# A change to a kernel

A Trainium2 kernel in Tile for eight cores. Each change is traced through the code before it is run; then its result is given, and at the end why.

## The inputs

From the reference program:

~~~python
D_MODEL = 2048
BATCH = 1
SEQ = 512
DEPTH = 1
CHUNK = 64
EPS = 1e-6
A_HEADS = 8
A_HEAD_DIM = 128
A_WIDTH = A_HEADS * A_HEAD_DIM
B_HEADS = 8
B_HEAD_DIM = 128
B_WIDTH = B_HEADS * B_HEAD_DIM
Q_RANK = 512
KV_RANK = 256
IDX_HEADS = 16
IDX_DIM = 128
TOPK_MAX = 256
Q_BLOCK = 128
REL_BUCKETS = 32
REL_MAX_DIST = 128
SPLIT_SIZES = (A_WIDTH, A_WIDTH, A_WIDTH, A_WIDTH,
               Q_RANK, KV_RANK, IDX_DIM, IDX_HEADS, B_WIDTH,
               D_MODEL, D_MODEL)
SPLIT_POINTS = tuple(sum(SPLIT_SIZES[:i + 1]) for i in range(len(SPLIT_SIZES) - 1))
IN_WIDTH = sum(SPLIT_SIZES)
kernel_name = 'hgrn2_dsa_gated_hybrid_block'
F32 = jnp.float32
_drawn_inputs = setup_float32
def setup_float32(seed: int = 0) -> dict:
    key = jax.random.key(0)
    ks = jax.random.split(key, 20)
    nrm = lambda k, shape, scale: jax.random.normal(k, shape, F32) * scale
    return {
        'x': nrm(ks[0], (BATCH, SEQ, D_MODEL), 1.0),
        'norm_w': 1.0 + nrm(ks[1], (DEPTH, D_MODEL), 0.02),
        'w_in': nrm(ks[2], (DEPTH, D_MODEL, IN_WIDTH), D_MODEL ** -0.5),
        'lb_table': nrm(ks[3], (DEPTH + 1, A_WIDTH), 0.1),
        'gnorm_a': 1.0 + nrm(ks[4], (DEPTH, A_HEAD_DIM), 0.02),
        'q_norm_w': 1.0 + nrm(ks[5], (DEPTH, Q_RANK), 0.02),
        'kv_norm_w': 1.0 + nrm(ks[6], (DEPTH, KV_RANK), 0.02),
        'w_uq': nrm(ks[7], (DEPTH, Q_RANK, B_WIDTH), Q_RANK ** -0.5),
        'w_qidx': nrm(ks[8], (DEPTH, Q_RANK, IDX_HEADS * IDX_DIM), Q_RANK ** -0.5),
        'w_ukv': nrm(ks[9], (DEPTH, KV_RANK, 2 * B_WIDTH), KV_RANK ** -0.5),
        'kidx_norm_w': 1.0 + nrm(ks[10], (DEPTH, IDX_DIM), 0.02),
        'kidx_norm_b': nrm(ks[11], (DEPTH, IDX_DIM), 0.02),
        'w_pa': nrm(ks[12], (DEPTH, A_WIDTH, D_MODEL), A_WIDTH ** -0.5),
        'w_pb': nrm(ks[13], (DEPTH, B_WIDTH, D_MODEL), B_WIDTH ** -0.5),
        'w_out': nrm(ks[14], (DEPTH, D_MODEL, D_MODEL), D_MODEL ** -0.5),
        'rel_bias': nrm(ks[15], (REL_BUCKETS, B_HEADS), 0.5),
        'final_norm_w': 1.0 + nrm(ks[16], (D_MODEL,), 0.02),
    }
def setup_float32(seed=0):
    import zlib
    import numpy as np
    out = dict(_drawn_inputs(seed))
    spreads = {}
    factors = {'norm_w': 4.827,
     'lb_table': 8.0,
     'gnorm_a': 8.0,
     'q_norm_w': 8.0,
     'kv_norm_w': 8.0,
     'kidx_norm_w': 8.0,
     'kidx_norm_b': 8.0,
     'rel_bias': 3.052,
     'final_norm_w': 2.902}
    for name, (base, spread) in spreads.items():
        noise = np.random.default_rng([zlib.crc32(name.encode()), seed]).standard_normal(out[name].shape)
        drawn = base * np.exp(spread * noise) if base else spread * noise
        out[name] = __import__('jax').numpy.asarray(drawn.astype(out[name].dtype))
    for name, factor in factors.items():
        out[name] = (out[name] * factor).astype(out[name].dtype)
    return out
def setup_inputs():
    return {k: jnp.asarray(v).astype(jnp.bfloat16) for k, v in setup_float32(0).items()}
~~~

## The kernel

This version passes the check below. Parts that the changes do not touch are left out, as marked.

~~~python
import math
import numpy as np
import ml_dtypes
from concourse import mybir, bass
from concourse.libnrt import PhysicalAddress, get_dma_mask_from_physical, logical_to_physical_core_id
F32 = mybir.dt.float32
F32R = mybir.dt.float32r
BF = mybir.dt.bfloat16
I32 = mybir.dt.int32
U16 = mybir.dt.uint16
ALU = mybir.AluOpType
ACT = mybir.ActivationFunctionType
# ... lines 13 to 61 left out
def kernel(tc, ins, outs):
# ... lines 63 to 75 left out
    def at(t, fn):
        plan.append((t, len(plan), fn))
    with tc.sbuf_pool(name="wp", bufs=12) as wp, tc.sbuf_pool(name="cst", bufs=1) as cst, \
# ... lines 79 to 125 left out
        wc = []
        L = {}
        def load_main(off, nm):
            t = W([128, 16, 128], nm)
            load(t[:], w_in[0, :, bass.ds(pid * 128 + off, 128)].rearrange("(k p) f -> p k f", p=128))
            L[nm] = t
        def load_m(off, nm, hs=(0, 1)):
            L.setdefault(nm, [])
            for hf in hs:
                t = W([128, 8, 256], f"{nm}{hf}")
                L["last"] = load(t[:], w_in[0, 1024 * hf:1024 * (hf + 1), bass.ds(pid * 256 + off, 256)].rearrange("(k p) f -> p k f", p=128))
                L[nm].append(t)
        def load_wc(i):
# ... lines 139 to 146 stand in the diff
                for lo, n, src in VROWS[1:]:
                    if lo >= 25:
                        src = src[bass.ds(pid * 128, 128)]
                    nc.sync.dma_start(out=vrow[lo:lo + n, :], in_=src.rearrange("(k p) -> k p", p=128))
        nw = cst.tile([128, 16], F32, name="nw")
        vf = cst.tile([128, 11], F32, name="vf")
        nhalf = cst.tile([128, 4], F32, name="nhalf")
        V.memset(nhalf[:], -0.5)
        sdiv = cst.tile([64, 3], F32, name="sdiv")
        V.memset(sdiv[:, 0:1], 1.0 / 512)
        V.memset(sdiv[:, 1:2], 1.0 / 256)
        V.memset(sdiv[:, 2:3], 1.0 / 128)
# ... lines 159 to 170 stand in the diff
                L["wqi"].append(t)
            load_main(0, "w_q")
            pen2 = cst.tile([128, 256], F32, name="pen2")
            inv = cst.tile([128, 512], BF, name="inv")
            for hf in range(2):
                nc.sync.dma_start(out=pen2[64 * hf:64 * hf + 64, :], in_=d_pen[bass.ds(pid, 1), 256 * hf:256 * hf + 256].to_broadcast([64, 256]))
            nc.sync.dma_start(out=inv[:], in_=d_inv[bass.ds(pid, 1), :].to_broadcast([128, 512]))
            L["pen2"], L["inv"] = pen2, inv
            oneh = cst.tile([32, 576], BF, name="oneh")
            nc.sync.dma_start(out=oneh[:], in_=d_onehot[bass.ds(pid, 1), :, :].rearrange("o b u -> (o b) u"))
            rb = cst.tile([32, 8], BF, name="rb")
            nc.sync.dma_start(out=rb[:], in_=ins["rel_bias"][:, :])
            L["oneh"], L["rb"] = oneh, rb
            masks = cst.tile([128, 6, 32], U16, name="masks")
            nc.sync.dma_start(out=masks[:], in_=d_mask[:, :, :])
            L["masks"] = masks
            L["wukv"] = []
            for k in range(2):
                t = cst.tile([128, 2048], BF, name=f"wukv{k}")
                load(t[:], ins["w_ukv"][0, 128 * k:128 * (k + 1), :])
                L["wukv"].append(t)
            L["wuq"] = []
            for k in range(2):
                t = W([128, 2, 1024], f"wuq{k}")
                load(t[:], ins["w_uq"][0, 256 * k:256 * (k + 1), :].rearrange("(k p) f -> p k f", p=128))
                L["wuq"].append(t)
# ... lines 197 to 205 stand in the diff
                L[nm] = t
        def loads5():
            L["wo"] = []
            for k in range(2):
                t = W([128, 8, 256], f"wo{k}")
                load(t[:], ins["w_out"][0, 1024 * k:1024 * (k + 1), :].rearrange("(k p) f -> p k f", p=128))
                L["wo"].append(t)
            xc = sb.tile([128, 4, 256], BF, name="xc")
            nc.sync.dma_start(out=xc[:], in_=ins["x"][0, :, bass.ds(pid * 256, 256)].rearrange("(b p) f -> p b f", p=128))
            fnw = cst.tile([128, 256], BF, name="fnw")
            nc.sync.dma_start(out=fnw[:], in_=ins["final_norm_w"][:].partition_broadcast(128))
            L["xc"], L["fnw"] = xc, fnw
        def rsqrt(o, v, P, n):
            G.tensor_tensor(out=o, in0=v, in1=nhalf[0:P, 0:n], op=ALU.pow)
        with tc.collective(replica_groups=ALL8, shared_outs=[kall[:], ckall[:], hTh[0][:], hTh[1][:], yy[:], bgT[:], mah[0][:], mah[1][:], zsall[0][:], zsall[1][:]], sems=13) as cc:
# ... lines 221 to 226 left out
            HL = sb.tile([128, 16, 2, 64], BF, name="HL", tag="T4b")
# ... lines 228 to 256 left out
            S.copy(HL[:, 8:16, 0, :], xw[:, 8:16, :])
            for hf in range(2):
                ks = slice(8 * hf, 8 * hf + 8)
                hl_op = V.tensor_tensor(out=HL[:, ks, 1, :], in0=xw[:, ks, :], in1=HL[:, ks, 0, :], op=ALU.subtract)
                if hf == 0:
                    L["hT_trig"] = hl_op.ins
            em = sb.tile([64, 1], F32, name="em")
            V.tensor_scalar(out=em[:], in0=mse[:], scalar1=EPS, scalar2=None, op0=ALU.mult)
            c1 = bank(pb, "c1")
            c2 = bank(pb, "c2")
            def cmm(k):
                l = HL[:, k, :, :]
# ... lines 269 to 275 stand in the diff
            V.tensor_copy(vf[:], vp[:, 16:27])
            V.tensor_scalar(out=vf[:, 8:9], in0=vf[:, 8:9], scalar1=0.5, scalar2=None, op0=ALU.mult)
            V.tensor_tensor(out=lbd[:, 0:1], in0=vf[:, 9:10], in1=vf[:, 10:11], op=ALU.subtract)
            S.activation(out=lbd[:, 1:2], in_=lbd[:, 0:1], func=ACT.Sigmoid)
            S.activation(out=lbd[:, 2:3], in_=lbd[:, 0:1], func=ACT.Sigmoid, scale=-1.0)
            loads2()
            sma = L["sma"] = sb.tile([128, 2, 512], F32, name="sma", tag="T4a")
            aps = [bank(pm, f"sma{j}") for j in range(2)]
            def ma_mm(j, k0, k1):
                for k in range(k0, k1):
                    T.matmul(aps[j][:], L["w_ma"][k // 8][:, k % 8, 128 * j:128 * j + 128], hTv[k // 8][:, :, k % 8, :], start=(k == 0), stop=(k == 15))
                if k1 == 16:
# ... lines 288 to 304 stand in the diff
                    def go():
                        if i == 0:
                            st["ps"] = bank(pm, nm)
                        for k in range(16 * i // n, 16 * (i + 1) // n):
                            T.matmul(st["ps"][:], wget(k), hTv[k // 8][:, :, k % 8, :], start=(k == 0), stop=(k == 15))
                        if i == n - 1:
                            post(st["ps"])
                    return go
                for i in range(n):
                    at(t0 + dt * i, step(i))
            def m_gate(t0, nm, dst, wn, dts=(0.53, 0.53)):
                def post(j):
                    def go(ps):
                        if j == 0 and nm not in L:
                            L[nm] = sb.tile([128, 2, 512], F32, name=nm, tag=dst)
                        S.activation(out=L[nm][:, j, :], in_=ps[:], func=ACT.Tanh, scale=0.5)
                    return go
                for j in range(2):
                    main_T(t0[j], nm, lambda k, j=j: L[wn][k // 8][:, k % 8, 128 * j:128 * j + 128], post(j), dt=dts[j])
# ... lines 324 to 336 left out
            def cnorm():
# ... lines 338 to 355 left out
            def ctransk():
# ... lines 357 to 363 left out
                bcast(0, kall[:], khl[:].rearrange("p a t -> p (a t)"))
                L["tk"] = tk
            def ctransq():
                tk = L["tk"]
                tq = bank(pt, "tq")
                for k in range(4):
                    T.transpose(tq[:, 64 * k:64 * k + 64], c_sb[:, 128 * k:128 * k + 128], ident[0:64, 0:64])
                V.tensor_tensor(out=cq32[:], in0=tq[:, 0:256].rearrange("p (a t) -> p a t", a=4), in1=vf[:, 0:4].unsqueeze(2).to_broadcast([128, 4, 64]), op=ALU.mult)
                V.tensor_copy(cqh[:, 0], cq32[:])
                V.tensor_tensor(out=cqh[:, 1], in0=cq32[:], in1=cqh[:, 0], op=ALU.subtract)
                V.tensor_tensor(out=ck[:], in0=tk[:, 64:192].rearrange("p (a t) -> p a t", a=2), in1=vf[:, 4:6].unsqueeze(2).to_broadcast([128, 2, 64]), op=ALU.mult)
                bcast(1, ckall[:], ck[:].rearrange("p a t -> p (a t)"))
# ... lines 376 to 384 stand in the diff
                        L["qi"] = sb.tile([128, 2, 16, 64], BF, name="qi", tag="T4e")
                    qi = L["qi"]
                    ps = bank(pb, f"qi{qd}")
                    for h in range(4):
                        n = 0
                        for k in range(4):
                            for a in range(2):
                                T.matmul(ps[:, 64 * h:64 * h + 64], L["wqi"][qd][:, k, 128 * h:128 * h + 128], cqh[:, a, k, :], start=(n == 0), stop=(n == 7))
                                n += 1
                    psv = ps[:, 0:256].rearrange("p (h t) -> p h t", h=4)
                    S.copy(qi[:, 0, 4 * qd:4 * qd + 4, :], psv)
                    V.tensor_tensor(out=qi[:, 1, 4 * qd:4 * qd + 4, :], in0=psv, in1=qi[:, 0, 4 * qd:4 * qd + 4, :], op=ALU.subtract)
                return go
            def score(i):
                def go():
                    qi = L["qi"]
                    ps = bank(pb, f"sc{i}")
                    for n, (a, b) in enumerate(((0, 0), (0, 1), (1, 0))):
                        T.matmul(ps[:], qi[:, a, 2 * i:2 * i + 2, :], kav[:, :, b, :], start=(n == 0), stop=(n == 2))
                    if i == 0:
                        L["acc"] = sb.tile([128, 512], F32, name="acc", tag="T2a")
                    acc = L["acc"]
                    if i == 0:
                        V.tensor_scalar(out=acc[:], in0=ps[:], scalar1=0.0, scalar2=wsel[:, i:i + 1], op0=ALU.max, op1=ALU.mult)
                    else:
                        rl = rot.tile([128, 512], F32, name="rl", tag="r2k", bufs=2)
# ... lines 411 to 420 stand in the diff
            oth = sb.tile([128, 128], F32, name="oth")
            thr = sb.tile([128, 1], F32, name="thr")
            selm = sb.tile([128, 512], BF, name="selm")
            def foldf():
                ps = bank(pb, "fold")
                T.matmul(ps[:], fold, L["acc"][:], start=True, stop=True)
                L["fold"] = ps
                V.tensor_tensor(out=sk[0:64, :], in0=ps[0:64, 0:256], in1=L["pen2"][0:64, :], op=ALU.add)
                V.tensor_tensor(out=sk[64:128, :], in0=ps[64:128, 256:512], in1=L["pen2"][64:128, :], op=ALU.add)
            def rnd(it):
                def go():
                    cur = sk if it == 0 else wk
                    V.max(m8[:, 8 * it:8 * it + 8], cur[:])
                    if it < 15:
                        V.match_replace(wk[:], m8[:, 8 * it:8 * it + 8], cur[:], 2 * NEG)
                return go
            def thresh():
                V.tensor_copy(oth[0:64, :], m8[64:128, :])
                V.tensor_copy(oth[64:128, :], m8[0:64, :])
                rev = bass.AP(oth[:].tensor, oth[:].offset + 127, [list(oth[:].ap[0]), [-1, 128]])
# ... lines 441 to 448 stand in the diff
            TE = TK + RD * 16
            TA = TE + 1.2
            at(TE, thresh)
            cum = sb.tile([128, 512], F32, name="cum")
            kA = sb.tile([128, 512], BF, name="kA", tag="mt0")
            qA = sb.tile([128, 512], BF, name="qA", tag="mt1")
            vA = sb.tile([128, 4, 128], BF, name="vA")
            A256 = sb.tile([128, 2, 256], BF, name="A256")
            A128 = sb.tile([128, 2, 128], BF, name="A128")
            Ad = sb.tile([128, 4, 128], BF, name="Ad")
            def post_f(ps):
                sg = sb.tile([128, 512], F32, name="sg", tag="a2", bufs=2)
                S.activation(out=sg[:], in_=ps[:], func=ACT.Sigmoid)
                L["sg"] = sg
            def post_f2():
                f = sb.tile([128, 512], F32, name="f", tag="a2", bufs=2)
                V.tensor_scalar(out=f[:], in0=L["sg"][:], scalar1=lbd[:, 2:3], scalar2=lbd[:, 1:2], op0=ALU.mult, op1=ALU.add)
                lf = sb.tile([128, 512], F32, name="lf", tag="a2", bufs=2)
                S.activation(out=lf[:], in_=f[:], func=ACT.Ln)
                S.activation(out=lbd[:, 3:4], in_=lbd[:, 0:1], func=ACT.Tanh)
                L["f"], L["lf"] = f, lf
            def post_f3():
                V.tensor_scalar(out=kA[:], in0=L["f"][:], scalar1=-1.0, scalar2=1.0, op0=ALU.mult, op1=ALU.add)
# ... lines 472 to 485 stand in the diff
                        L["vps"] = bank(pm, "m_i")
                    vps = L["vps"]
                    for k in range(16):
                        for a in range(2):
                            T.matmul(vps[64 * a:64 * a + 64, 128 * b:128 * b + 128], hTv[k // 8][:, 2 * b + a, k % 8, :], L["w_i"][:, k, :], start=(k == 0), stop=(k == 15))
                    if b == 3:
# ... lines 492 to 498 stand in the diff
                    bp = bank(pt, f"bp{a}")
                    T.matmul(bp[0:8, 0:n], L["rb"][:], L["oneh"][:, lo:lo + n], start=True, stop=True)
                    S.copy(bv[:, lo:lo + n], bp[0:8, 0:n])
                d_bv = dr.tile([8, 576], BF, name="d_bv")
                nc.sync.dma_start(out=d_bv[:], in_=bv[:])
                L["d_bv"] = d_bv
            def bias2():
                d_bv = L["d_bv"]
                bias = sb.tile([128, 4, 512], BF, name="bias", tag="T4e")
                for h in range(8):
                    src = d_bv[:]
# ... lines 510 to 517 stand in the diff
                for h in range(8):
                    n = 0
                    for k in range(4):
                        for a in range(2):
                            T.matmul(ps[:, 64 * h:64 * h + 64], L["wuq"][k // 2][:, k % 2, h * 128:(h + 1) * 128], cqh[:, a, k, :], start=(n == 0), stop=(n == 7))
                            n += 1
                psv = ps[:].rearrange("p (h t) -> p h t", h=8)
                S.copy(qt[:, 0], psv)
# ... lines 526 to 533 stand in the diff
                        L["wkT"] = sb.tile([128, 8, 256], BF, name="wkT", tag="T4c")
                    wukv = L["wukv"]
                    tp = pt.tile([128, 4, 256], BF, name="tp", tag="t")
                    for hh in range(4):
                        h = 4 * h2 + hh
                        for c in range(2):
# ... lines 540 to 547 stand in the diff
            def qcf(c):
                def go():
                    ps = bank(pb, f"qc{c}")
                    for h in range(8):
                        for a in range(2):
# ... lines 553 to 571 stand in the diff
                    ps = bank(pb, f"lg{i}")
                    for c in range(2):
                        T.matmul(ps[:], qc[:, c, 2 * i:2 * i + 2, :], ckv[:, :, c, :], start=(c == 0), stop=False)
                    T.matmul(ps[:], flip, L["bias"][:, i, :], start=False, stop=False)
# ... lines 576 to 582 stand in the diff
                    T.matmul(lg[i][:], negi, selm[:], start=False, stop=True)
                return go
            def mx_(i):
                def go():
                    ps = lg[i]
                    mx = rot.tile([128, 1], F32, name="mx", tag="mx", bufs=4)
                    V.reduce_max(out=mx[:], in_=ps[:], axis=AX.X, negate=True)
                    P = rot.tile([128, 512], BF, name="P", tag="r1k", bufs=4)
                    sm = rot.tile([128, 1], F32, name="sm", tag="sm", bufs=4)
                    S.activation(out=P[:], in_=ps[:], func=ACT.Exp, bias=mx[:], accum_out=sm[:])
                    L[f"P{i}"] = (P, sm)
                return go
            def pt_(i):
# ... lines 596 to 623 left out
                    for h in (2 * i, 2 * i + 1):
                        for c in range(2):
                            T.matmul(yo[:, 64 * h:64 * h + 64], L["wukv"][c][:, 256 * h + 128:256 * h + 256], pc[:, c, 64 * h:64 * h + 64], start=(c == 0), stop=(c == 1))
                return go
            for i in range(4):
                at(TA + 0.01 * i, mask_(i))
                at(TA + (0.1, 0.8, 1.5, 2.1)[i], mx_(i))
                at(TA + (2.0, 2.7, 3.4, 4.1)[i], pt_(i))
                at(TA + (3.4, 4.2, 5.0, 5.8)[i], pcf(i))
                at(TA + (4.0, 4.8, 5.6, 6.4)[i], yof(i))
            def ybf():
                yb = sb.tile([128, 512], BF, name="yb")
                V.tensor_tensor(out=yb[:], in0=L["yo"][:], in1=bgT[:].rearrange("p r t -> p (r t)"), op=ALU.mult)
# ... lines 637 to 645 stand in the diff
                th = rot.tile([128, 512], F32, name="th", tag="Db", bufs=4)
                S.activation(out=th[:], in_=ps[:], func=ACT.Tanh, scale=0.5)
                V.scalar_tensor_tensor(out=ga[:], in0=th[:], scalar=1.0, in1=ps[:], op0=ALU.add, op1=ALU.mult)
            def post_b(ps):
                th = rot.tile([128, 512], F32, name="th", tag="Db", bufs=4)
                S.activation(out=th[:], in_=ps[:], func=ACT.Tanh, scale=0.5)
                L["bth"] = (th, ps)
            def post_b2():
# ... lines 654 to 663 stand in the diff
                    cv = cum[:].rearrange("p (b two h) -> p b two h", two=2, h=h)
                    ref = cv[:, :, 0, h - 1:h].to_broadcast([128, nb, h])
                    D = rot.tile([128, nb, 2, h], F32, name="D", tag="Db", bufs=4)
                    G.tensor_tensor(out=D[:, :, 0, :], in0=ref, in1=cv[:, :, 0, :], op=ALU.subtract)
                    G.tensor_tensor(out=D[:, :, 1, :], in0=cv[:, :, 1, :], in1=ref, op=ALU.subtract)
                    L[f"D{h}"] = D
                return go
            def lev_e(li, h):
                def go():
                    D = L[f"D{h}"]
                    E = rot.tile([128, 256 // h, 2, h], BF, name="E", tag="E", bufs=9)
                    S.activation(out=E[:].rearrange("p b two h -> p (b two h)"), in_=D[:].rearrange("p b two h -> p (b two h)"), func=ACT.Exp)
                    L[f"E{h}"] = E
                return go
            def lev_m(li, h):
                def go():
                    E = L[f"E{h}"]
                    Gt = rot.tile([128, 512], BF, name="Gt", tag="Gt", bufs=4)
                    Gv = Gt[:].rearrange("p (b two h) -> p b two h", two=2, h=h)
                    kv_ = kA[:].rearrange("p (b two h) -> p b two h", two=2, h=h)
                    qv_ = qA[:].rearrange("p (b two h) -> p b two h", two=2, h=h)
                    G.tensor_tensor(out=Gv[:, :, 0, :], in0=kv_[:, :, 0, :], in1=E[:, :, 0, :], op=ALU.mult)
                    G.tensor_tensor(out=Gv[:, :, 1, :], in0=qv_[:, :, 1, :], in1=E[:, :, 1, :], op=ALU.mult)
                    L[f"Gt{h}"] = Gt
                return go
            def lev_p(li, h):
                def go():
                    Gt = L[f"Gt{h}"]
                    if h in (256, 64, 128, 4):
                        L["lvb"] = bank(pt, f"lv{h}")
                    ps = L["lvb"]
                    if h == 256:
                        for b in range(2):
                            T.matmul(ps[:, 256 * b:256 * b + 256], Gt[:, 128 * b:128 * b + 128], Gt[:, 256:512], start=True, stop=True)
                        S.copy(A256[:], ps[:].rearrange("p (b f) -> p b f", b=2))
                    elif h == 64:
                        for b in range(4):
                            T.matmul(ps[0:64, 128 * b + 64:128 * b + 128], Gt[:, 128 * b:128 * b + 64], Gt[:, 128 * b + 64:128 * b + 128], start=True, stop=True)
                    elif h == 32:
                        for b in range(4):
                            for a in range(2):
                                c0 = 128 * b + 64 * a
                                T.matmul(ps[64 * a:64 * a + 32, c0 + 32:c0 + 64], Gt[:, c0:c0 + 32], Gt[:, c0 + 32:c0 + 64], start=True, stop=True)
                        pv = ps[:].rearrange("p (b f) -> p b f", b=4)
                        S.copy(Ad[0:64, :, 64:128], pv[0:64, :, 64:128])
                        for a in range(2):
                            S.copy(Ad[64 * a:64 * a + 32, :, 64 * a + 32:64 * a + 64], pv[64 * a:64 * a + 32, :, 64 * a + 32:64 * a + 64])
                    elif h == 128:
                        for b in range(2):
                            T.matmul(ps[:, 128 * b:128 * b + 128], Gt[:, 256 * b:256 * b + 128], Gt[:, 256 * b + 128:256 * b + 256], start=True, stop=True)
                    else:
                        compact(ps, {16: 256, 8: 384, 4: 0, 2: 128, 1: 256}[h], Gt, Gt)
                        if h == 8:
                            S.copy(A128[:], ps[:, 0:256].rearrange("p (b f) -> p b f", b=2))
                            L["lvx"] = ps
                        if h == 1:
                            compact(ps, 384, kA, qA)
                            L["lvy"] = ps
                return go
            def compact(ps, c0, l, r):
                for b in range(4):
                    for q in range(4):
                        o = 128 * b + 32 * q
                        T.matmul(ps[32 * q:32 * q + 32, c0 + 32 * b:c0 + 32 * b + 32], l[:, o:o + 32], r[:, o:o + 32], start=True, stop=True,
                                 tile_position=(0, 32 * q))
            Ac = L["Ac"] = sb.tile([128, 4, 32], BF, name="Ac")
            def cpred(l, ps, c0):
                V.copy_predicated(Ac[:], L["masks"][:, l, :].unsqueeze(1).to_broadcast([128, 4, 32]), ps[:, c0:c0 + 128].rearrange("p (b f) -> p b f", b=4))
            def lev_cx():
                cpred(0, L["lvx"], 256)
                cpred(1, L["lvx"], 384)
            def lev_cy():
                for l, c0 in ((2, 0), (3, 128), (4, 256), (5, 384)):
                    cpred(l, L["lvy"], c0)
# ... lines 738 to 747 stand in the diff
                ops = bank(pt, "ops")
                for b in range(4):
                    terms = [(Ad[:, b, :], b)]
                    if b == 1:
                        terms.append((A128[:, 0, :], 0))
                    if b == 3:
                        terms.append((A128[:, 1, :], 2))
                    if b >= 2:
                        terms += [(A256[:, s_, 128 * (b - 2):128 * (b - 1)], s_) for s_ in range(2)]
                    for n, (l, s_) in enumerate(terms):
                        T.matmul(ops[:, 128 * b:128 * b + 128], l, vA[:, s_, :], start=(n == 0), stop=(n == len(terms) - 1))
                L["ops"] = ops
            def obr2():
# ... lines 761 to 764 left out
                    S.activation(out=sqo[:], in_=ops[:, 128 * b:128 * b + 128], func=ACT.Square, accum_out=so[:, b:b + 1])
                V.tensor_scalar(out=so[:], in0=so[:], scalar1=1.0 / 128, scalar2=EPS * 512, op0=ALU.mult, op1=ALU.add)
                ro = sb.tile([128, 4], F32, name="ro")
                rsqrt(ro[:], so[:], 128, 4)
                on = sb.tile([128, 4, 128], BF, name="on")
                V.tensor_tensor(out=on[:], in0=ops[:].rearrange("p (b f) -> p b f", b=4), in1=ro[:].unsqueeze(2).to_broadcast([128, 4, 128]), op=ALU.mult)
                L["on"] = on
            def yaf():
                tp = pt.tile([128, 4, 128], BF, name="otp", tag="t")
                for b in range(4):
                    T.transpose(tp[:, b, :], L["on"][:, b, :], identb)
                ya = sb.tile([128, 512], BF, name="ya")
                V.scalar_tensor_tensor(out=ya[:], in0=tp[:].rearrange("p b f -> p (b f)"), scalar=vf[:, 8:9], in1=L["ga"][:], op0=ALU.mult, op1=ALU.mult)
# ... lines 778 to 784 stand in the diff
            at(TY + 1, mtf)
            def paf(h):
                def go():
                    ps = bank(pm, "pa")
                    for j in range(2):
                        for k in range(8):
                            T.matmul(ps[:, 256 * j:256 * j + 256], L["w_pa"][:, k, 128 * j:128 * j + 128], yaall[:, k, 256 * h:256 * h + 256], start=(k == 0), stop=(k == 7))
                    hs = slice(256 * h, 256 * h + 256)
                    t1 = rot.tile([128, 2, 256], F32, name="t1", tag="Db", bufs=4)
                    V.scalar_tensor_tensor(out=t1[:], in0=L["sma"][:, :, hs], scalar=1.0, in1=ps[:].rearrange("p (j t) -> p j t", j=2), op0=ALU.add, op1=ALU.mult)
                    t1s[h] = t1
                return go
            def pbf(h):
                def go():
                    ybv = yball.rearrange("p r (h t) -> p r h t", h=8)
                    ps = bank(pm, "pbm")
                    for j in range(2):
                        for k in range(8):
                            T.matmul(ps[:, 256 * j:256 * j + 256], L["w_pb"][:, k, 128 * j:128 * j + 128], ybv[:, 4 * h:4 * h + 4, k, :], start=(k == 0), stop=(k == 7))
                    hs = slice(256 * h, 256 * h + 256)
                    t2 = rot.tile([128, 2, 256], F32, name="t2", tag="Db", bufs=4)
                    mt = sb.tile([128, 2, 256], BF, name=f"mt{h}", tag=f"mt{h}")
                    V.scalar_tensor_tensor(out=t2[:], in0=L["smb"][:, :, hs], scalar=1.0, in1=ps[:].rearrange("p (j t) -> p j t", j=2), op0=ALU.add, op1=ALU.mult)
# ... lines 808 to 814 stand in the diff
            at(TP + 6.3, pbf(1))
            plan.sort(key=lambda p: (p[0], p[1]))
            for _, _, fn in plan:
                fn()
            z = sb.tile([128, 4, 256], F32, name="z", tag="T4e")
            fin = sb.tile([128, 2, 2, 256], BF, name="fin", tag="T4c")
            wo, xc, fnw = L["wo"], L["xc"], L["fnw"]
            zs = [sb.tile([128, 2], F32, name=f"zs{h}") for h in range(2)]
            zr = [sb.tile([128, 2], F32, name=f"zr{h}") for h in range(2)]
            def warm(n):
                wps = bank(pt, "warm")
                for _ in range(n):
                    T.matmul(wps[:], identb, yball[:, 0, :], start=True, stop=True)
            def outp(h, mid=None):
                mav = mah[h][:].rearrange("p r (j t) -> p r j t", j=2)
                for b in range(2):
                    bb = 2 * h + b
                    ps = bank(pb, f"z{bb}")
                    for k in range(16):
                        T.matmul(ps[:, 0:256], mav[:, k // 2, k % 2, 128 * b:128 * b + 128], wo[k // 8][:, k % 8, :], start=(k == 0), stop=(k == 15))
                    V.scalar_tensor_tensor(out=z[:, bb, :], in0=ps[:, 0:256], scalar=0.5, in1=xc[:, bb, :], op0=ALU.mult, op1=ALU.add)
                    zq = rot.tile([128, 256], BF, name="zq", tag="zq", bufs=2)
                    S.activation(out=zq[:], in_=z[:, bb, :], func=ACT.Square, accum_out=zs[h][:, b:b + 1])
                    if b == 0 and mid:
                        mid()
                bcast(8 + h, zsall[h][:], zs[h][:])
            def norm(h):
                V.tensor_reduce(out=zr[h][:], in_=zsall[h][:].rearrange("p r b -> p b r"), axis=AX.X, op=ALU.add)
                V.tensor_scalar(out=zr[h][:], in0=zr[h][:], scalar1=1.0 / 2048, scalar2=EPS, op0=ALU.mult, op1=ALU.add)
                rsqrt(zr[h][:], zr[h][:], 128, 2)
# ... lines 845 to 847 left out
            def send(h):
                for arm in tc.SwitchCoreId([mybir.EngineType.Pool, mybir.EngineType.SP], n=ARMS):
                    rank = arm.logical % 8
                    dst = logical_to_physical_core_id((arm.logical - rank) % 128, arm.node_id_4 & 1, trn_type="TRN2")
                    free = get_dma_mask_from_physical(arm.pa.phys, dst)
                    mask = sum(1 << e for e in [e for e in range(16) if free >> e & 1][:NE])
                    pa = PhysicalAddress.from_phys(dst, node_id=arm.node_id_4)
                    cc.remote_dma(fa[:, h, rank, :], fin[:, h].rearrange("p b f -> p (b f)"), remote_sem=cc.sems[10 + h],
                                  pid=pa.pnc, routing_id=pa.rid, dma_engine_mask=mask)
                    if rank == 0:
                        cc.wait_inc(cc.sems[10 + h], 8 * NE, acquire=[fa[:, h]])
                        for b in range(2):
# ... lines 860 to 868 stand in the diff
~~~

## The check

Each version is built for the chip and then run in the instruction-level simulator with its race detector on. The run must end, and the outputs must be finite and agree with the reference within bounds. A version can fail by a data race, a semaphore race, a deadlock, NaN or inf, wrong values, a read of memory that it has not written, or a refusal by the build. The simulator fills memory that was never written with NaN and refuses most reads of bytes that still belong to an earlier tile. Tile gives a tile its slot at its first write; tiles of one tag take their slots in the order in which the code first writes them, while other ready work may be reordered; a deadlock over slots is found when the kernel is built. The race detector takes semaphore waits and drains, with what follows from them, as order. Queue order serves between TensorE's matmuls and transposes, except in the row-tile case below; on another engine it does not order a compute instruction's write after an earlier compute instruction's read, whatever the distance. It also counts as data races, when nothing orders them, two engines on one PSUM bank and 32-partition quadrant, reads included; two matmuls from different row tiles of one tiling mode into one bank and quadrant; and two Pool instructions in which different Q7 cores both read or both write the same 16 partitions, the cores being counted from each operand's start partition. A wait on an engine's compute instruction covers its earlier compute instructions. Most reads of SBUF or PSUM bytes last written under another tensor's name are refused, padding included.

## Change 1, to the kernel above

~~~diff
--- before.py
+++ after.py
@@ -139,8 +139,8 @@
             t = W([128, 2, 912], f"wc{i}")
             load(t[:], w_in[0, 256 * i:256 * (i + 1), 4096:5008].rearrange("(k p) f -> p k f", p=128))
             wc.append(t)
-        for i in range(4):
-            if i == 3:
+        for i in range(3):
+            if i == 2:
                 load_m(6032, "w_ma", (0,))
             load_wc(i)
             if i == 2:
@@ -159,12 +159,14 @@
         one1 = cst.tile([128, 1], F32, name="one1")
         V.memset(one1[:], 1.0)
         def loads2():
-            L["wqi"] = []
             load_m(6032, "w_ma", (1,))
             tc.add_manual_dep(L["last"].ins, L["hT_trig"].name, mybir.DependencyInfo(mybir.DependencyClass.Sync, mybir.DependencyReason.DATA), reason="send first")
-            for i in range(4, 8):
+            for i in range(3, 8):
                 load_wc(i)
+            load_m(8080, "w_mb")
+        def loads2b():
             load_main(1024, "w_f")
+            L["wqi"] = []
             for k in range(4):
                 t = W([128, 4, 512], f"wqi{k}")
                 load(t[:], ins["w_qidx"][0, :, 512 * k:512 * k + 512].rearrange("(k p) f -> p k f", p=128))
@@ -197,9 +199,8 @@
             load_main(2048, "w_i")
         def loads3():
             load_main(3072, "w_g")
+        def loads4():
             load_main(5008, "w_b")
-        def loads4():
-            load_m(8080, "w_mb")
             for nm in ("w_pa", "w_pb"):
                 t = W([128, 8, 256], nm)
                 load(t[:], ins[nm][0].rearrange("(k p) f -> p k f", p=128))
@@ -269,7 +270,7 @@
                 w = wc[k // 2]
                 T.matmul(c1[:], l, w[:, k % 2, 0:512], start=(k == 0), stop=(k == 15))
                 T.matmul(c2[:, 0:400], l, w[:, k % 2, 512:912], start=(k == 0), stop=(k == 15))
-            for k in range(6):
+            for k in range(4):
                 cmm(k)
             vp = pt.tile([128, 32], BF, name="vp", tag="t")
             T.transpose(vp[:, 0:27], vrow[0:27, :], identb[0:27, 0:27])
@@ -288,17 +289,18 @@
                     S.activation(out=sma[:, j, :], in_=aps[j][:], func=ACT.Tanh, scale=0.5)
             ma_mm(0, 0, 8)
             ma_mm(1, 0, 8)
+            cmm(4)
+            cmm(5)
+            ma_mm(0, 8, 16)
             cmm(6)
             cmm(7)
-            ma_mm(0, 8, 16)
+            ma_mm(1, 8, 12)
             cmm(8)
             cmm(9)
-            ma_mm(1, 8, 12)
-            cmm(10)
-            cmm(11)
             ma_mm(1, 12, 16)
-            for k in range(12, 16):
+            for k in range(10, 16):
                 cmm(k)
+            loads2b()
             def main_T(t0, nm, wget, post, n=8, dt=0.53):
                 st = {}
                 def step(i):
@@ -376,9 +378,9 @@
                 wiv = c_sb[:, 896:912].rearrange("p (i two) -> p i two", two=2)
                 S.copy(wsel[0:64, :], wiv[:, :, 0])
                 S.copy(wsel[64:128, :], wiv[:, :, 1])
-            at(39.7, cnorm)
-            at(44.6, ctransk)
-            at(45.2, ctransq)
+            at(35.0, cnorm)
+            at(39.5, ctransk)
+            at(40.1, ctransq)
             def qidx(qd):
                 def go():
                     if qd == 0:
@@ -411,10 +413,10 @@
                         S.activation(out=rl[:], in_=ps[:], func=ACT.Relu)
                         V.scalar_tensor_tensor(out=acc[:], in0=rl[:], scalar=wsel[:, i:i + 1], in1=acc[:], op0=ALU.mult, op1=ALU.add)
                 return go
-            for qd, t in enumerate((46.9, 48.3, 49.7, 51.1)):
+            for qd, t in enumerate((41.2, 42.6, 44.0, 45.4)):
                 at(t, qidx(qd))
             for i in range(8):
-                at(52.7 + 0.8 * i, score(i))
+                at(46.6 + 0.8 * i, score(i))
             sk = sb.tile([128, 256], F32, name="sk")
             wk = sb.tile([128, 256], F32, name="wk")
             m8 = sb.tile([128, 128], F32, name="m8")
@@ -441,8 +443,8 @@
                 V.tensor_tensor(out=m8[:], in0=m8[:], in1=rev, op=ALU.max)
                 V.tensor_reduce(out=thr[:], in_=m8[:], axis=AX.X, op=ALU.min)
                 V.scalar_tensor_tensor(out=selm[:], in0=L["fold"][:], scalar=thr[:], in1=L["inv"][:], op0=ALU.is_lt, op1=ALU.max)
-            at(59.6, foldf)
-            TK = 60.6
+            at(53.6, foldf)
+            TK = 54.6
             RD = 0.97
             for it in range(16):
                 at(TK + RD * it, rnd(it))
@@ -472,14 +474,14 @@
                 V.tensor_tensor_scan(out=cum[:], data0=one1[:].to_broadcast([128, 512]), data1=L["lf"][:], initial=0.0, op0=ALU.mult, op1=ALU.add)
                 G.memset(Ad[:], 0.0)
                 G.memset(L["Ac"][:], 0.0)
-            at(46.5, post_f2)
-            at(48.0, post_f3)
+            at(46.9, post_f2)
+            at(48.5, post_f3)
             def post_q(ps):
                 th = rot.tile([128, 512], F32, name="th", tag="Db", bufs=4)
                 S.activation(out=th[:], in_=ps[:], func=ACT.Tanh, scale=0.5)
                 V.scalar_tensor_tensor(out=qA[:], in0=th[:], scalar=1.0, in1=ps[:], op0=ALU.add, op1=ALU.mult)
-            main_T(40.4, "m_f", lambda k: L["w_f"][:, k, :], post_f)
-            main_T(58.5, "m_q", lambda k: L["w_q"][:, k, :], post_q)
+            main_T(40.3, "m_f", lambda k: L["w_f"][:, k, :], post_f, dt=0.75)
+            main_T(52.4, "m_q", lambda k: L["w_q"][:, k, :], post_q)
             def val(b):
                 def go():
                     if b == 0:
@@ -492,7 +494,7 @@
                         S.copy(vA[:], vps[:].rearrange("p (b f) -> p b f", b=4))
                 return go
             for b in range(4):
-                at((64.5, 66.1, 67.3, 71.5)[b], val(b))
+                at((62.3, 63.6, 66.5, 67.7)[b], val(b))
             def bias1():
                 bv = sb.tile([8, 576], BF, name="bv")
                 for a, (lo, n) in enumerate(((0, 512), (512, 64))):
@@ -510,8 +512,8 @@
                     tap = bass.AP(src.tensor, src.offset + h * 576, [[1, 64], [1, 512]])
                     nc.sync.dma_start(out=bias[64 * (h % 2):64 * (h % 2) + 64, h // 2, :], in_=tap)
                 L["bias"] = bias
-            at(51.0, bias1)
-            at(54.0, bias2)
+            at(46.2, bias1)
+            at(52.0, bias2)
             def qproj():
                 qt = sb.tile([128, 2, 8, 64], BF, name="qt", tag="T2b")
                 ps = bank(pb, "qps")
@@ -526,8 +528,8 @@
                 L["qt"], L["psq"] = qt, psv
             def qsub():
                 V.tensor_tensor(out=L["qt"][:, 1], in0=L["psq"], in1=L["qt"][:, 0], op=ALU.subtract)
-            at(62.7, qproj)
-            at(65.2, qsub)
+            at(56.7, qproj)
+            at(59.2, qsub)
             def wkt(h2):
                 def go():
                     if h2 == 0:
@@ -540,8 +542,8 @@
                             T.transpose(tp[:, hh, 128 * c:128 * c + 128], wukv[c][:, 256 * h:256 * h + 128], identb)
                     S.copy(L["wkT"][:, 4 * h2:4 * h2 + 4, :], tp[:])
                 return go
-            at(65.6, wkt(0))
-            at(67.2, wkt(1))
+            at(58.6, wkt(0))
+            at(60.2, wkt(1))
             qc = sb.tile([128, 2, 8, 64], F32R, name="qc")
             ckb = sb.tile([128, 2, 8, 64], BF, name="ckb")
             ckt = sb.tile([128, 4, 256], BF, name="ckt")
@@ -553,19 +555,19 @@
                             T.matmul(ps[:, 64 * h:64 * h + 64], L["wkT"][:, h, 128 * c:128 * c + 128], L["qt"][:, a, h, :], start=(a == 0), stop=(a == 1))
                     S.mul(qc[:, c], ps[:].rearrange("p (h t) -> p h t", h=8), 128 ** -0.5)
                 return go
-            at(68.9, qcf(0))
-            at(69.4, qcf(1))
+            at(62.9, qcf(0))
+            at(63.4, qcf(1))
             def ckbf():
                 for c in range(2):
                     G.tensor_copy(ckb[:, c], ckv[:, :, c, :].bitcast(F32))
-            at(62.5, ckbf)
+            at(58.6, ckbf)
             def cktf():
                 for c in range(2):
                     tp = pt.tile([128, 4, 128], BF, name="ctp", tag="t")
                     for b in range(4):
                         T.transpose(tp[:, b, :], ckb[:, c, 2 * b:2 * b + 2, :], identb)
                     S.copy(ckt[:, :, 128 * c:128 * c + 128], tp[:])
-            at(68.4, cktf)
+            at(61.4, cktf)
             lg = [None] * 4
             def logit(i):
                 def go():
@@ -576,7 +578,7 @@
                     lg[i] = ps
                 return go
             for i in range(3):
-                at(70.0 + 0.85 * i, logit(i))
+                at(64.0 + 0.85 * i, logit(i))
             at(TA + 0.025, logit(3))
             def mask_(i):
                 def go():
@@ -637,9 +639,9 @@
                 bcast(5, yball, yb[:])
             TY = TA + 6.5
             at(TY, ybf)
-            at(53.0, loads3)
-            at(61.8, loads4)
-            at(62.5, loads5)
+            at(51.0, loads3)
+            at(63.0, loads4)
+            at(64.5, loads5)
             bg = sb.tile([128, 8, 64], BF, name="bg")
             def post_g(ps):
                 ga = L["ga"] = sb.tile([128, 512], F32, name="ga", tag="a2", bufs=2)
@@ -654,10 +656,10 @@
                 th, ps = L["bth"]
                 V.scalar_tensor_tensor(out=bg[:].rearrange("p r t -> p (r t)"), in0=th[:], scalar=1.0, in1=ps[:], op0=ALU.add, op1=ALU.mult)
                 bcast(3, bgT[:], bg[:], "R p S f -> S p R f", a2a=True)
-            m_gate((87.4, 92.0), "smb", "T4b", "w_mb")
-            main_T(82.0, "m_g", lambda k: L["w_g"][:, k, :], post_g, dt=0.6)
+            m_gate((35.2, 58.3), "smb", "T4b", "w_mb")
+            main_T(75.8, "m_g", lambda k: L["w_g"][:, k, :], post_g, dt=0.6)
             at(TA + 4.7, post_b2)
-            main_T(76.6, "m_b", lambda k: L["w_b"][:, k, :], post_b, dt=0.6)
+            main_T(70.4, "m_b", lambda k: L["w_b"][:, k, :], post_b, dt=0.6)
             def lev_d(li, h):
                 def go():
                     nb = 256 // h
@@ -738,10 +740,10 @@
                 for q in range(4):
                     G.tensor_copy(Ad[32 * q:32 * q + 32, :, 32 * q:32 * q + 32], Ac[32 * q:32 * q + 32, :, :])
             for li, h in enumerate((256, 64, 32, 128, 16, 8, 4, 2, 1)):
-                at(52.0 + 1.22 * li, lev_d(li, h))
-                at(55.5 + 1.22 * li, lev_e(li, h))
-                at(65.0 + 1.27 * li, lev_m(li, h))
-                at(66.6 + 1.27 * li, lev_p(li, h))
+                at(47.5 + 1.22 * li, lev_d(li, h))
+                at(50.5 + 1.22 * li, lev_e(li, h))
+                at(59.7 + 1.27 * li, lev_m(li, h))
+                at(60.8 + 1.27 * li, lev_p(li, h))
             at(TE + 0.85, lev_cx)
             at(TE + 0.9, lev_cy)
             def obr():
@@ -778,7 +780,7 @@
                 bcast(4, yaall, ya[:])
             at(TA + 3.0, obr)
             at(TA + 6.0, obr2)
-            at(88.2, yaf)
+            at(82.2, yaf)
             t1s = {}
             def mtf():
                 L["mt"] = sb.tile([128, 8, 2, 64], BF, name="mt", tag="T2b")
@@ -808,7 +810,7 @@
                     V.tensor_tensor(out=mt[:], in0=t1s[h][:], in1=t2[:], op=ALU.add)
                     bcast(6 + h, mah[h][:], mt[:].rearrange("p j t -> p (j t)"))
                 return go
-            TP = 96.5
+            TP = 88.0
             at(TP, paf(0))
             at(TP + 2.1, pbf(0))
             at(TP + 4.2, paf(1))
@@ -860,9 +862,10 @@
                             nc.sync.dma_start(out=out[0, 256 * h + 128 * b:256 * h + 128 * b + 128, :].rearrange("p (r f) -> p r f", r=8),
                                               in_=fa[:, h, :, 256 * b:256 * b + 256])
             outp(0)
-            outp(1, lambda: norm(0))
+            norm(0)
             fins(0)
             send(0)
+            outp(1)
             norm(1)
             fins(1)
             send(1)
~~~

### Trace

1. Hunks in order.
- Prologue: three `wc` loads instead of four; `w_ma` half 0 goes before `wc2`.
- `loads2`: `w_ma` half 1, `wc3..7`, then both `w_mb` halves. New `loads2b`: `w_f`, `wqi0..3`, `w_q`, small constants, `wukv`, `wuq`, `w_i`.
- `loads3`/`loads4`: `w_b` moves to `loads4`, and `w_mb` leaves it.
- `cmm`/`ma_mm`: new interleaving in banks `c1`, `c2`, `aps`; `loads2b()` is called after it.
- Times of `cnorm`, `ctransk`, `ctransq`, `qidx`, `score`, `foldf`, `TK`: earlier.
- `post_f2` 46.9, `post_f3` 48.5 (both later); `m_f` 40.3 with `dt=0.75`; `m_q`, `val`, `bias1`, `bias2`, `qproj`, `wkt`, `qcf`, `ckbf`, `cktf`, `logit` earlier.
- `m_gate` at 35.2 and 58.3 (tile `smb`, tag `T4b`); `m_g`, `m_b` earlier.
- `lev_d`, `lev_e`, `lev_m`, `lev_p` earlier (tags `Db`, `E`, `Gt`); `yaf`, `TP` earlier.
- Tail: `norm(0)`, `fins(0)`, `send(0)` before `outp(1)`, with no `mid`.

2. Prologue and `cmm`. `cmm(k)` reads `wc[k // 2]`. Are the list entries present at each call? `cmm(0..3)` needs `wc0`, `wc1`, loaded in the prologue. `cmm(4)`, `cmm(5)` need `wc2`, also in the prologue. `cmm(6)` needs `wc3`, appended in `loads2()`, which is called before `sma` is made. The sequence is 0–3, 4, 5, 6, 7, 8, 9, 10–15: each k once, `start` at 0 and `stop` at 15. `ma_mm(0, 8, 16)` and `ma_mm(1, 8, 12)`, `(1, 12, 16)` read `w_ma[1]`, loaded first in `loads2`. The accumulation groups are complete.

3. The manual dependency uses `L["last"]`, set in `load_m`. In `loads2` it is read right after `load_m(6032, "w_ma", (1,))`, before the `w_mb` loads overwrite it. It still names the `w_ma` half 1 load, and `hT_trig` is set at `HL`'s first subtraction, earlier. Closed.

4. Slots of `wp`, `bufs=12`, taking all printed `W` tiles as one tag (the body of `W` is left out). Order: `wc0`, `wc1`, `w_ma0`, `wc2`, `w_ma1`, `wc3..7`, `w_mb0`, `w_mb1`: twelve. `w_f` is the thirteenth and is issued after all `cmm` and `ma_mm`, so ten tiles have had their last readers. Live are `w_mb` twice; `w_f`, four `wqi`, `w_q`, two `wuq`, `w_i` make eleven. At 51.0 `m_f` is over (45.55) and `qidx` is over (45.4), so `w_g` makes seven. At 63.0 the second gate has finished at 58.3 + 7·0.53 = 62.01; live are `w_i`, `w_g`, and `w_b`, `w_pa`, `w_pb` make five, then `wo` seven. No cycle appears on this account.

5. Does every name exist when read? `L["wqi"]`, `L["w_f"]`, `L["wuq"]`, `L["pen2"]` come from `loads2b()`, called before the plan is run. `L["w_mb"]` comes from `loads2`. `w_g` at 51.0 precedes 75.8, and `w_b` at 63.0 precedes 70.4. `qidx` at 41.2 follows `ctransq` at 40.1, and `foldf` at 53.6 follows `score(7)` at 52.2. All defined.

6. `smb` takes tag `T4b` after `HL`. `HL` is read by `cmm`, all traced before the plan. The first write of `smb` is at 38.91, after them. Other users of the tag in left-out lines cannot be seen; the printed ones agree.

7. `bias` takes tag `T4e` after `qi`. `bias2` is at 52.0 while `score(7)`, a reader of `qi`, is at 52.2. Can that lock? The bias DMAs would wait for `score(7)`, which needs `qi`, `kav`, `acc`, `rl` and a bank, none of them produced by a later DMA in the printed plan. The wait resolves.

8. The recurrence path: `m_f` steps run at 40.3, 41.05, …, 45.55, and the last calls `post_f`, which sets `L["sg"]`. `post_f2` at 46.9 sets `L["f"]` and `L["lf"]`. `post_f3` at 48.5 holds `V.tensor_tensor_scan(out=cum[:], ... data1=L["lf"][:], ...)`, directly under the `kA` line of that function. It is the only printed write to `cum`.

9. Who reads `cum`? `lev_d`: `cv = cum[:].rearrange(...)`, then `G.tensor_tensor(out=D[:, :, 0, :], in0=ref, in1=cv[:, :, 0, :], op=ALU.subtract)`. Its times are now `47.5 + 1.22 * li`: li=0 (h=256) at 47.5, li=1 (h=64) at 48.72, li=4 at 52.38, li=8 at 57.26. `post_f3` is at 48.5. So does li=0 run first? `plan.sort(key=lambda p: (p[0], p[1]))` puts 47.5 before 48.5, and `for _, _, fn in plan: fn()` traces in that order. `lev_d(0, 256)` therefore issues its two Pool subtractions before any instruction writing `cum` exists.

10. Could something close it? `cum = sb.tile([128, 512], F32, name="cum")` is a bare tile with no memset in the printed lines. Tile derives a read-after-write only from earlier accesses, so the later scan becomes a write after a read and cannot supply the value. Before the change li=0 was at 52.0 against `post_f3` at 48.0; the edit moved one 4.5 earlier and the other 0.5 later, and they crossed. `cum` also has no slot at that point, since a slot comes with the first write. The read is of memory never written, on every schedule.

11. Remaining level steps: `lev_e` at 50.5 + 1.22·li trails `lev_d` by 3.0, so three `D` tiles are live and the fourth `lev_d` at 51.16 follows `lev_e(0)`; tag `Db` has four buffers. `lev_m(0)` at 59.7 follows `post_q` at 56.11. `lev_p` li=8 at 70.96 precedes `lev_cy` at TE + 0.9 = 71.02, with TE = 54.6 + 15.52 = 70.12. `lev_cx` at 70.97 follows li=5 at 67.15. These hold.

12. `pm` banks: `post_b` at 74.6 keeps its bank until `post_b2` at 76.02, while `m_g` starts at 75.8, so at least two are wanted; `aps` already held two together. `yaf` at 82.2 follows `obr2` at 77.32 and `post_g` at 80.0. Tail: `norm(0)` reads `zsall[0]` after `bcast(8, ...)` in `outp(0)`; `outp(1)` with `mid=None` skips the call. Nothing further is found.

13. Weighing: the slots, the accumulation groups and the tail hold as far as printed. The fault met first is `lev_d(0, 256)` at 47.5 reading `cum` ahead of the scan at 48.5; it is certain and does not depend on timing. The forecast is a read of never-written memory, reported either while the kernel is built around a tile without a writer or at the Pool subtraction. NaN reaching `D` and `E`, or a builder's refusal or deadlock over the slotless tile, are less likely names for the same fault.

Verdict before the run: it reads memory that it has not written, or goes out of bounds (chance of passing: 3 in 100).

### Result

The version read memory that it had not written, or went out of bounds.

~~~text
concourse.bass_interp.WorkerFailure: Worker process crashed during simulation: 1 (exit code 1), 2 (exit code 1), 3 (exit code 1), 4 (exit code 1), 5 (exit code 1), 6 (exit code 1), 7 (exit code 1), 8 (exit code 1)
Worker 1 raised RuntimeError: Attempt to read data for sbuf tensor cum_367 (id: 84) accessed memory that's uninitialized
(The other workers' errors are in this exception's `raised`, and on stderr.)
~~~

## Trying a fix

Steps 9 and 10 found this fault: Worker 1's uninitialized read of sbuf tensor `cum_367` is `lev_d(0, 256)` at 47.5, traced ahead of the scan in `post_f3` at 48.5. The repair must trace that scan first; moving `post_f3` keeps all nine level times.

~~~diff
--- before.py
+++ after.py
@@ -476,5 +476,5 @@
                 G.memset(L["Ac"][:], 0.0)
             at(46.9, post_f2)
-            at(48.5, post_f3)
+            at(47.45, post_f3)
             def post_q(ps):
                 th = rot.tile([128, 512], F32, name="th", tag="Db", bufs=4)
~~~

At 47.45 the scan follows `post_f2` at 46.9, which sets `f` and `lf`, and precedes the first `lev_d` at 47.5, so all nine level reads find `cum` written. `kA`, `Ad` and `Ac` are only written earlier, and the `Db` rotation is unchanged. The remaining risk is a second fault hidden by the crash, in the new `wp` load order, the left-out lines or the reordered tail with `send(0)` before `outp(1)`. A pass is more likely than not. Chance of passing: 79 in 100.

The patched version passed the check.

The run confirms that the first `lev_d` finds `cum` written, and no hidden fault showed in the simulator; the patched version was not run on a chip. The patch cures the fault with one number and gives up only the later place of `post_f3`; all nine level times stay. Placing `lev_d` later than 48.5 would be another place to mend, by the code. No other hunk was tested alone.

## Why change 1 failed

Tile takes dependencies from accesses already traced, and the code fixes trace order: `plan.sort(key=lambda p: (p[0], p[1]))`, then `fn()` in turn. A read traced ahead of the first write has nothing to wait for. Before the change, 48.0 against 52.0 protected these lines. By the code a chip would be harmed (not run): stale bytes would pass through `D`, `E` and `Gt` into `A256`.

The trace in hindsight. Step 9 decided it, comparing 47.5 with 48.5 under the sort; step 10 added the old pair, 52.0 and 48.0. Recounted times agree: `m_f` ends at 45.55, TE is 70.12, `lev_d` for li=3 is at 51.16. The message comes from the simulator, so the build did go through, which settles step 13's doubt about a builder's refusal or deadlock. Step 4 rests on the left-out body of `W`, step 6 on left-out users of `T4b`. The patched version keeps both, and step 7's `bias2` at 52.0 before `score(7)` at 52.2, so they pass this check.

To carry over. When entries of a time-sorted plan in Tile are moved, compare each reader's new time with that of the entry that writes the value it needs: a read traced ahead of that write gets no wait for it.
